# A change to a kernel

A Trainium2 kernel in raw Bass. Each change is traced through the code before it is run; then its result is given, and at the end why.

## The inputs

From the reference program:

~~~python
D_MODEL = 1024
BATCH = 1
SEQ = 256
DEPTH = 2
HEAD_DIM = 64
BLOCK = 128
LRU_WIDTH = D_MODEL // 2
LRU_BLOCKS = 8
LRU_BLOCK = LRU_WIDTH // LRU_BLOCKS
CONV_WIDTH = 4
LRU_C = 8.0
FOX_HEADS = (D_MODEL // 2) // HEAD_DIM
DIL_HEADS = (D_MODEL // 2) // HEAD_DIM
DIL_PATTERN = ((128, 1), (512, 4), (2048, 16))
SWA_Q_HEADS = (D_MODEL // 2) // HEAD_DIM
SWA_KV_HEADS = 2
SWA_WINDOW = 128
MEM_LEN = 256
XA_HEADS = 4
XA_HEAD_DIM = D_MODEL // XA_HEADS
D_FF = 4 * D_MODEL
ROPE_THETA = 10000.0
EPS = 1e-6
N_EVEN = (DEPTH + 1) // 2
N_ODD = DEPTH // 2
FOX_W = FOX_HEADS * HEAD_DIM
DIL_W = DIL_HEADS * HEAD_DIM
SWA_QW = SWA_Q_HEADS * HEAD_DIM
SWA_KW = SWA_KV_HEADS * HEAD_DIM
AB_IN = 2 * LRU_WIDTH + 3 * FOX_W + FOX_HEADS
AB_MIX = LRU_WIDTH + FOX_W
CD_IN = 3 * DIL_W + SWA_QW + 2 * SWA_KW
CD_MIX = DIL_W + SWA_QW
DEPTH_2 = 1
GRID_W = 64
N_Q_HEADS = 8
N_KV_HEADS = 2
ATTN_WIDTH = N_Q_HEADS * HEAD_DIM
KV_WIDTH = N_KV_HEADS * HEAD_DIM
Q_BLOCK = 128
DN_HEADS = 8
def setup_inputs(seed=0):
    out = dict(first_inputs(seed))
    for name, value in second_inputs(seed + 1).items():
        if name != "x":
            out[name + "_2"] = value
    return out
def setup_inputs(seed=0):
    import zlib
    import numpy as np
    out = dict(_drawn_inputs(seed))
    spreads = {}
    factors = {'lru_b_a': 8.0,
     'lru_b_i': 3.425,
     'cd_sink': 8.0,
     'xa_norm': 3.073,
     'b_ada_2': 5.005,
     'norm1_w_2': 3.358,
     'q_norm_w_2': 8.0,
     'k_norm_w_2': 8.0,
     'dn_norm_w_2': 7.719,
     'norm2_w_2': 3.332}
    for name, (base, spread) in spreads.items():
        noise = np.random.default_rng([zlib.crc32(name.encode()), seed]).standard_normal(out[name].shape)
        drawn = base * np.exp(spread * noise) if base else spread * noise
        out[name] = __import__('jax').numpy.asarray(drawn.astype(out[name].dtype))
    for name, factor in factors.items():
        out[name] = (out[name] * factor).astype(out[name].dtype)
    return out
~~~

## The kernel

This version passes the check below. Parts that the changes do not touch are left out, as marked.

~~~python
import itertools
import math
from contextlib import ExitStack
import numpy as np
import concourse.bass as bass
from concourse import mybir
F32 = mybir.dt.float32
ALU = mybir.AluOpType
ACT = mybir.ActivationFunctionType
AX = mybir.AxisListType
P = 128
S = 256
D = 1024
DC = D // P
# ... lines 15 to 17 left out
HD = 64
NE = 16
CAP = 2 * S // NE
EG = P // CAP
# ... lines 22 to 28 left out
NCOL = 0
# ... lines 30 to 38 left out
NCON = 0
# ... lines 40 to 134 left out
def program(nc, a, out, plan):
    ctx = ExitStack()
    with ctx:
        def sb(name, n):
            return ctx.enter_context(nc.sbuf_tensor(name, [P, n], F32))
        def sem(name):
            return ctx.enter_context(nc.semaphore(name))
        ring = sb("ring", SLOTS * UNIT)
        xTt, hTt, side = sb("xT", DC * S), sb("hT", DC * S), sb("side", 2080)
        cols, cons, small_w = sb("cols", NCOL), sb("cons", NCON), sb("small_w", 64 + 256 + 128)
# ... lines 145 to 155 left out
        def col(name, i=0, n=1):
            at = COLS[name][0] + i
            return cols[:, at:at + n]
# ... lines 159 to 165 left out
        xT, hT, memT = view(xTt, 0, DC, S), view(hTt, 0, DC, S), view(side, 0, DC, S)
        qT, kT, vt, yT = (view(arena, 2048 * i, *((2, 1024) if i == 2 else (DC, S))) for i in range(4))
        pr2, pr, pT = view(arena, 8192, 4, 2, S), view(arena, 9216, 2, 2, S), view(arena, 10240, 2, 512)
        sq, epsm = view(arena, 8192, DC, S), view(more, 1152, P)
# ... lines 170 to 235 left out
        NDENSE = len(units)
        NU = 6
        XSLOT = SLOTS + 4
        LSLOT, ASLOT, TSLOT, GSLOT, R0, R1 = ((GATES_AT - SLOTS + i) % SLOTS for i in range(SLOTS))
        slot_of = [u % SLOTS for u in range(GATES_AT)] + [R0, R1, R0, R1, R0, R1, LSLOT, R0]
        d_LT, d_AT, d_TT = (view(ring, i * UNIT, 2, 16, P) for i in (LSLOT, ASLOT, TSLOT))
        def last_in(slot, u):
            before = [v for v in range(u) if slot_of[v] == slot]
            return before[-1] if before else None
        def slot_at(i):
            return (ring, i * UNIT) if i < SLOTS else {SLOTS: (arena, 4096), SLOTS + 1: (arena, 0), XSLOT: (extra, 0)}[i]
        def halves_at(i):
            if i == SLOTS + 2:
                return (arena, 8192), (cons, LAST)
            t, at = slot_at(i)
            return (t, at), (t, at + UNIT // 2)
        def slot_ap(u):
            w, nr, ncol = units[u]
            if u == NDENSE + ONCE:
                return [t[:, at:at + n] for t, at, n in PIECES]
            if u == NDENSE + TWICE:
                return [t[:, at + i:at + i + 256] for t, at, n in QUARTERS for i in range(0, n, 256)]
            if u >= NDENSE:
                return [t[:, at:at + UNIT // 2] for t, at in halves_at(slot_of[u])]
            t, at = slot_at(slot_of[u])
            return t[:, at:at + (nr // P) * ncol].rearrange("p (c n) -> p c n", n=ncol)
        ESLOT = [XSLOT, ASLOT, TSLOT, SLOTS, R1, SLOTS + 1, LSLOT, R0, GSLOT, SLOTS + 2]
        ONCE = len(ESLOT)
        TWICE = ONCE + 1
        QUARTERS = ((arena, 11264, 1792), (more, 1024, 256), (rt, 0, 256), (small_w, 64, 256), (side, 1536, 512), (hTt, 1024, 1024))
        PIECES = (cons, DEAD, 1024), (xTt, 0, 2048), (more, 0, 1024)
        for e in range(NE):
            for j in range(NU):
                i = NU * e + j
                units.append((a["w_experts"][i], D, 512))
                slot_of.append(SLOTS + 3 if i == ONCE else SLOTS + 5 if i == TWICE else ESLOT[(i - (i > ONCE) - (i > TWICE)) % len(ESLOT)])
        nth = [slot_of[:u + 1].count(slot_of[u]) for u in range(len(units))]
        sga, sgd = view(ring, GSLOT * UNIT, DC, S), view(ring, GSLOT * UNIT + DC * S, DC, S)
        loaded = [sem(f"slot_loaded{i}") for i in range(SLOTS + 6)]
# ... lines 275 to 282 stand in the diff
        mw_ready, mh_ready = sem("mixer_weights_summed"), sem("mixer_rows_summed")
        m1_copied, mout_ready = sem("mixer_first_product_copied"), sem("mixer_blocks")
        mv_copied, mv_ready = sem("mixer_value_copied"), sem("mixer_values")
        q1_copied, out_ready, g16_ready = sem("cross_first_product_copied"), sem("cross_blocks"), sem("query_norm_scaled")
        vw_ready, vh_ready, vp_ready, v_ready = sem("value_weights_summed"), sem("memory_summed"), sem("value_copied"), sem("values")
        ws_ready, q_copied, q_ready = sem("weights_and_rows_summed"), sem("first_product_copied"), sem("quarters")
        norm_sq, h_ready = sem("norm_squares"), sem("h_ready")
        sum_ready, raw_ready, raw_act = sem("squares_summed"), sem("raw_rows"), sem("raw_rows_scalar")
        mn_ready = sem("mem_normed")
        pads, uc_ready, gin_ready, gth_ready = sem("pads_zeroed"), sem("u_convolved"), sem("gelu_inner"), sem("gelu_tanh")
        hb_ready, ly_ready, la_ready = sem("half_biases"), sem("lru_exponent"), sem("lru_decay")
        lw_ready, lx_ready, lru_out = sem("lru_ratio"), sem("lru_root"), sem("lru_out")
        sp_abs, sp_exp, f_ready = sem("softplus_abs"), sem("softplus_exp"), sem("forget_cumulated")
        rot_ready = sem("rotated")
        mx_ready, p_ready, pn_ready, pt_ready = sem("row_max"), sem("probs_raw"), sem("probs_scaled"), sem("probs_turned")
        hid_ready = sem("mlp_squared")
        us_ready, ut_ready = sem("up_weights_summed"), sem("up_rows_summed")
        p1_copied, pre_ready = sem("up_first_product_copied"), sem("up_blocks")
        c_tanh, c_ready, ada_ready = sem("c_tanh"), sem("c_silu"), sem("modulation_summed")
        c_stored, c_row_in = sem("c_stored"), sem("c_row_loaded")
        cin_ready, cv_ready, cvt_ready, cvs_ready = sem("conv_in"), sem("convolved"), sem("conv_tanh"), sem("conv_silu")
        l2_sq, l2_ready = sem("head_squares"), sem("head_normed")
        ba_th, g_ready, gc_ready, gx_ready = sem("beta_tanh"), sem("log_decay"), sem("cumulated"), sem("decay_rate")
        dd_ready, dec_ready, er_ready = sem("decay_diff"), sem("decay_exp"), sem("decay_row_exp")
        kg_ready, kd_ready, ekd_ready, ekx_ready = sem("decayed_kq"), sem("decayed_k_rows"), sem("tile_decay"), sem("tile_exp")
        dn_ready, dzt_ready = sem("delta_gated"), sem("dz_tanh")
        mg_ready = sem("merged")
        rt_mx, rt_e, aff_ready = sem("router_max"), sem("router_exp"), sem("affinity")
        raw_n1_ready, dk_scaled = sem("raw_rows_and_shift"), sem("dk_scaled")
        rt_root, sh_ready = sem("token_root"), sem("shift_times_router")
        sel_ready, P_ready, PG_ready = sem("selection"), sem("one_hot"), sem("one_hot_gated")
        eth_ready, eg_ready, hg_ready = sem("expert_tanh"), sem("expert_gate"), sem("expert_hidden")
        fin_dve, fin_act = sem("result_chunks_vector"), sem("result_chunks_scalar")
        last_part = [sem(f"last_unit_part{i}_loaded") for i in range(4)]
        dve_step, act_step = sem("dve_step"), sem("act_step")
        blocks_out, blocks_in, inv_out = sem("blocks_stored"), sem("blocks_loaded"), sem("inverses_stored")
        tc_in, tt_in, t64_in = sem("small_inverses_loaded"), sem("diagonals_loaded"), sem("wide_inverses_loaded")
        one_ready, tt_zero, t64_zero, solved = sem("identity"), sem("diagonals_zeroed"), sem("wide_zeroed"), sem("solved")
        inv_ready, s_zero = sem("head_roots_inverted"), sem("states_zeroed")
# ... lines 322 to 338 left out
        HALF = (slice(0, 4), slice(4, 8))
        TOK = (slice(0, P), slice(P, S))
# ... lines 341 to 352 left out
        def block_of(layer, which):
            rows_ = kT if which == "k" else qT
            at_ = 4 * (which != "q0")
            return [rows_[:, at_ + 2 * f:at_ + 2 * f + 2, TOK[t]] for t in range(TT) for f in range(2)]
# ... lines 357 to 393 left out
        def _(pe):
# ... lines 395 to 451 left out
            def norm_of_sum(tag, squares_=sq, b=None):
# ... lines 453 to 470 left out
            def norm(tag, sq=sq):
                ps = fill(f"norm_{tag}")
                for c in range(DC):
                    pe.wait_ge(norm_sq, 8 * NORMS.index(tag) + c + 1)
                    last = mm(ps[:, 0:S], ones, sq[:, c, :], c == 0, c == DC - 1)
# ... lines 476 to 671 left out
            def gate_up(e, between=None):
# ... lines 673 to 675 left out
                for m in range(4):
# ... lines 677 to 683 left out
                    rows_ = CAP * (e % EG)
                    for k in range(2):
                        for q in range(4):
                            last = mm(ps[quad(q), :], xe[m // 2][:, 2 * (m % 2) + k, rows_:rows_ + CAP], w[k][:, 512 * q:512 * q + 512],
# ... lines 688 to 715 left out
                            piece = w[4 * i + q] if u == NDENSE + TWICE else part[:, q, :]
                            last = mm(ps[quad(q), 0:S], hgT[:, f % 2, (f // 2) * CAP:(f // 2 + 1) * CAP], piece,
                                      f == 0, f == 7)
                    mark(last, f"dn{e}", m == 1, u)
            def combine(e):
                copied(pe, f"dn{e}", f"pg{e}")
                for q in range(4):
                    for c in range(2):
                        last = nc.tensor.matmul(pb[:, 4 + q, c * S:(c + 1) * S], yq[quad(q), c * P:(c + 1) * P],
                                                PGq[quad(q), :], start=False, stop=e == NE - 1, skip_group_check=True)
                    if e == NE - 1:
                        mark(last, f"sum{q}")
            def begin_sums():
                for q in range(4):
                    for c in range(2):
                        nc.tensor.matmul(pb[:, 4 + q, c * S:(c + 1) * S], ident, xT[:, 2 * q + c, :], start=c == 0, stop=False,
                                         skip_group_check=True)
                ps = fill("gt2_rows", 3)
                for q in range(4):
                    for c in range(2):
                        last = mm(ps[quad(q), c * P:(c + 1) * P], modc[:, 40 + 2 * q + c:41 + 2 * q + c].broadcast_to([P, CAP]), ident,
                                  True, True)
                mark(last, "gt2_rows")
            def first_unit():
                u = at[0]
                at[0] += 1
                w = slot_ap(u)
                ps = [fill(f"ab_u{b}") for b in range(2)]
                for k in range(DC):
                    if k % 2 == 0:
                        if k < 6:
                            pe.wait_ge(first_part[k // 2], 16)
                        else:
                            pe.wait_ge(loaded[slot_of[u]], 16)
                    pe.wait_ge(raw_x_ready, k + 1)
                    for b in range(2):
                        for j in range(2):
                            last = nc.tensor.matmul(ps[b][:, j * S:(j + 1) * S], w[:, k, (2 * b + j) * P:(2 * b + j + 1) * P], raw_x[:, k, :],
# ... lines 754 to 765 stand in the diff
            ps = fill("ab_f")
            for k in range(DC):
                ready(k)
                last = mm(ps[0:8, 0:S], w_f[:, k, :], hT[:, k, :], k == 0, k == DC - 1)
            mark(last, "ab_f")
            columns("ab_gate", hT)
            pe.wait_ge(lru_w_in, 16)
            pe.wait_ge(late_in, 16)
            for c in range(4):
                pe.wait_ge(uc_ready, c + 1)
                ps = fill(f"lr{c}")
                for j in range(2):
                    last = mm(ps[:, j * S:(j + 1) * S], lru_w[:, 4 * j + c, :], uc[:, c, :], True, True)
                mark(last, f"lr{c}")
            columns("ab_q", hT)
            columns("ab_k", hT)
            w, u = take()
            rows("ab_v", hT, w, u, 0, 512)
            def fox_ready():
                copied(pe, *(f"ab_{t}{i}" for t in "qk" for i in range(2)))
                pe.wait_ge(f_ready, 1)
            paired(FOX, {"fox": fox_ready}, between_fox, lead_fox, {"fox": lambda: copied(pe, "ab_v0", "ab_v1")})
            norm_of_sum("mem", hT, 4)
            copied(pe, "o6")
            project(7, final=True)
            def cross_columns(layer, which, banks, middle=None):
                w, u = take()
                cross_unit[layer, which] = u
                m = [view(t, 0, 4, S) for t in (lru_w_, rtp)] if which == "k" else [hT[:, HALF[b_], :] for b_ in range(2)]
                n = 3 * layer + THREE.index(which)
                ps = {}
                place = {"1": (0, 0), "2": (0, 0), "4": (0, 1), "5": (1, 0), "3": (1, 0), "6": (2, 0), "7": (2, 1)}
                lhs = {"1": w[:, HALF[0], FEAT[0]], "5": vw[0], "6": vw[1], "7": w[:, HALF[0], FEAT[1]], "4": vw[2],
                       "2": w[:, HALF[1], FEAT[0]], "3": w[:, HALF[1], FEAT[1]]}
                rhs = {"1": m[0][:, :, TOK[0]], "5": vh[0], "6": vh[1], "7": vh[2], "4": m[1][:, :, TOK[1]],
                       "2": m[1][:, :, TOK[0]], "3": vh[3]}
                for x in "1567423":
                    b, side_ = place[x]
# ... lines 804 to 826 left out
            def cross(layer):
# ... lines 828 to 830 left out
                for i in range(2):
# ... lines 832 to 835 left out
                    rows_ = {"11": lambda k: m[0][:, k, TOK[0]], "12": lambda k: m[1][:, k, TOK[0]], "22": lambda k: m[1][:, k, TOK[1]]}
                    rows_ |= {f"s{j + 1}": lambda k, j=j: vh[j][:, k, :] for j in range(4)}
# ... lines 838 to 840 left out
                    for n, (j, l, r, sums, weights) in enumerate((((0, 0), "11", "11", 0, 0), ((3, 1), "12", "21", 0, 0),
# ... lines 842 to 850 left out
                        for k in range(4):
                            last = nc.tensor.matmul(pv[j[0]][:, FEAT[j[1]]], rows_[l](k), cols_[r](k),
# ... lines 853 to 906 left out
            def mlp(layer):
# ... lines 908 to 913 left out
                for i in range(8):
# ... lines 915 to 918 left out
                    rows_ = {"11": lambda k: h[:, k, TOK[0]], "12": lambda k: h[:, 4 + k, TOK[0]], "22": lambda k: h[:, 4 + k, TOK[1]]}
                    rows_ |= {f"s{j + 1}": lambda k, j=j: hsum[j][:, k, :] for j in range(4)}
# ... lines 921 to 927 left out
                    for n in order:
# ... lines 929 to 935 left out
                        for k in range(4):
                            last = nc.tensor.matmul(pq[j[0]][:, FEAT[j[1]]], rows_[l](k), cols_[r](k),
# ... lines 938 to 987 left out
            def mixer_rows():
# ... lines 989 to 991 left out
                rows_ = {"11": hT[:, HALF[0], TOK[0]], "12": hT[:, HALF[1], TOK[0]], "22": hT[:, HALF[1], TOK[1]],
# ... lines 993 to 998 left out
                for n, (x, (b, side_), l, r, weights) in enumerate(products):
# ... lines 1000 to 1003 left out
                    for k in range(4):
                        last = nc.tensor.matmul(pv[b][:, FEAT[side_]], rows_[l][:, k, :], cols_[r][:, k, :],
# ... lines 1006 to 1034 left out
            def norms_of_last():
                sums = [fill("norm_final"), fill("norm_n1")]
                pe.wait_ge(sum_ready, SUMMED.index("final") + 1)
                mm(sums[0][:, 0:S], ones, sq[:, 0, :], True, False)
                mm(sums[1][:, 0:S], ones, raw(0), True, False)
                mm(sums[1][:, 0:S], epsm, sq[:, 0, :], False, False)
                pe.wait_ge(norm_sq, 8 * NORMS.index("final") + 16)
                mm(sums[1][:, 0:S], ones, raw(FINISHED[7]), False, False)
                mark(mm(sums[1][:, 0:S], epsm, sq[:, FINISHED[7], :], False, True), "norm_n1")
                mark(mm(sums[0][:, 0:S], ones, sq[:, FINISHED[7], :], False, True), "norm_final")
# ... lines 1045 to 1110 left out
            def decay_rows(p, banks):
                ps = [fill(f"gr{2 * p + e}", banks[e]) for e in range(2)]
                for d in range(2):
                    for e in range(2):
                        pick = HD * e + 8 * d + 2 * p + e
                        rows_ = slice(HD * e, HD * e + NE)
                        last = mm(ps[e][:, 2 * d * P:2 * (d + 1) * P], ident[rows_, pick:pick + 1].broadcast_to([NE, P]),
                                  decays[rows_, 2 * d * P:2 * (d + 1) * P], True, True)
# ... lines 1119 to 1173 left out
            def one(b, rows_, at, n, l, r):
                return mm(pb[rows_, b, at:at + n], l, r, True, True)
# ... lines 1176 to 1317 left out
            def token_sums(k):
                for t in range(TT):
                    last = nc.tensor.matmul(pb[:, 4, 32 + t:33 + t], sq[:, k, TOK[t]], ones[:, 0:1],
# ... lines 1321 to 1327 left out
            pe.wait_ge(norm_sq, 8 * NORMS.index("n2") + 8)
# ... lines 1329 to 1373 left out
                turn_gates(e)
                turn_hidden(e)
                down(e)
                combine(e)
        def full(eng, name):
            b, m, _ = fillings[name]
            eng.wait_ge(filled[b], m)
            return pb[:, b, :], freed[b]
        def pairs(ps):
            return ps.rearrange("p (a b) -> p a b", a=2)
        def fours(ps):
            return ps.rearrange("p (a b) -> p a b", a=4)
        @block.sync
        def _(sp):
            def row_blocks(t, d, b):
                return t[64 * d + 16 * b:64 * d + 16 * b + 16, :].rearrange("n (i c) -> i n c", i=NB)
            def store_blocks():
                copied(sp, "kk6", "kk7")
                for d in range(2):
                    for b in range(4):
                        sp.dma_start(row_blocks(blk_d, d, b), d_LT[rows_of(b), d, :, rows_of(b)]).then_inc(blocks_out, 16)
                sp.wait_ge(blocks_out, 128)
                sp.dma_start(s_A[0:HD, :], blk_d[0:HD, :]).then_inc(blocks_in, 16)
                sp.dma_start(s_L[HD:P, :], blk_d[HD:P, :]).then_inc(blocks_in, 16)
            def load_inverses():
                sp.wait_ge(solved, 1)
                sp.dma_start(inv_d, s_R).then_inc(inv_out, 16)
                sp.dma_start(invT_d, s_RT).then_inc(inv_out, 16)
                sp.wait_ge(inv_out, 32)
                for b in range(4):
                    sp.dma_start(Tc[rows_of(b), :, :], row_blocks((inv_d, invT_d)[b % 2], b % 2, b)).then_inc(tc_in, 16)
                sp.wait_ge(tt_zero, 1)
                for d in range(2):
                    for b in range(4):
                        sp.dma_start(d_TT[rows_of(b), d, :, rows_of(b)], row_blocks((invT_d, inv_d)[d], d, b)).then_inc(tt_in, 16)
                sp.wait_ge(t64_zero, 1)
                for b in range(4):
                    sp.dma_start(T64[rows_of(b), :, rows_of(b % 2)], row_blocks((inv_d, invT_d)[b // 2], b // 2, b)).then_inc(t64_in, 16)
            def load_quarters(places, at):
# ... lines 1413 to 1419 stand in the diff
                    sp.dma_start(lru_w_[:, :], a["lru_w"]).then_inc(lru_w_in, 16)
                    sp.dma_start(cons[:, EARLY:NCON], a["cons"][:, EARLY:NCON]).then_inc(late_in, 16)
                before = NDENSE - 1 if u == NDENSE + ESLOT.index(GSLOT) else last_in(slot_of[u], u)
                if u == 8:
                    sp.wait_ge(c_ready, 1)
                    sp.dma_start(c_d, csil).then_inc(c_stored, 16)
                    sp.wait_ge(c_stored, 16)
                if u == GATES_AT + 3:
                    load_inverses()
                if u == GATES_AT - 4:
                    sp.dma_start(extra[:, :], units[NDENSE][0]).then_inc(loaded[XSLOT], 16)
                if u == NDENSE:
                    continue
                if u == NDENSE - 2:
                    full(sp, "X6_10")
                    full(sp, "X6_11")
                if u == NDENSE + ESLOT.index(ASLOT):
                    for name in ("do00", "do01", "do10", "do11"):
                        full(sp, name)
                if u == NDENSE + ESLOT.index(SLOTS):
                    sp.wait_ge(dn_ready, 2)
                    load_quarters(QUARTERS[:4], 0)
                if before in ada_units:
                    sp.wait_ge(ada_ready, ada_units[before] + 1)
                elif before is not None:
                    b, m = unit_read[before]
                    sp.wait_ge(filled[b], m)
                if u == NDENSE + ESLOT.index(SLOTS + 2):
                    full(sp, "router")
                if u == NDENSE + TWICE:
                    full(sp, "h2_11")
                    load_quarters(QUARTERS[4:], sum(n for _, _, n in QUARTERS[:4]))
                    continue
                if u == NDENSE + ONCE:
                    at = 0
                    for (t, where, n), name in zip(PIECES, (None, "gt2_rows", "selT")):
                        if name is not None:
                            full(sp, name)
                        sp.dma_start(t[:, where:where + n], w[:, at:at + n]).then_inc(loaded[SLOTS + 3], 16)
                        at += n
                    continue
                if slot_of[u] == SLOTS + 2:
                    for i, half_ in enumerate(slot_ap(u)):
                        sp.dma_start(half_, w[:, i * UNIT // 2:(i + 1) * UNIT // 2]).then_inc(loaded[SLOTS + 2], 16)
                    continue
                t, at = slot_at(slot_of[u])
                n = nr // P * ncol
                if u == 0:
# ... lines 1468 to 1473 stand in the diff
                    for i in range(4):
                        part = slice(i * UNIT // 4, (i + 1) * UNIT // 4)
                        sp.dma_start(t[:, at:at + UNIT][:, part], w[:, part]).then_inc(last_part[i], 16)
                if before in (up_unit[0, 0], up_unit[1, 0]):
                    full(sp, "norm_mlp0" if before == up_unit[0, 0] else "norm_mlp1")
                    sp.dma_start(c_row, c_d.rearrange("p k -> (p k)").unsqueeze(0).broadcast_to([P, D])).then_inc(c_row_in, 16)
                if u == GATES_AT:
                    store_blocks()
            for i in range(2):
                sp.wait_ge(fin_dve, i + 1)
                sp.wait_ge(fin_act, i + 1)
                sp.dma_start(out.rearrange("(c p) t -> p c t", p=P)[:, 4 * i:4 * i + 4, :], hT[:, 4 * i:4 * i + 4, :]).then_inc(out_sent, 16)
            sp.wait_ge(out_sent, 32)
        @block.gpsimd
        def _(pool):
            b, done = product_done["mixer", "qd", "3"]
            pool.wait_ge(filled[b], done)
            pool.wait_ge(mn_ready, 9)
            for c in range(DC):
                nc.gpsimd.tensor_scalar(raw(c), memT[:, c, :], col("mem_norm1", c), None, ALU.mult).then_inc(mn_ready, 1)
            pool.wait_ge(pads, 2)
            nc.gpsimd.memset(s_R, 0.0).then_inc(one_ready, 1)
            pool.wait_ge(one_ready, 1)
            nc.gpsimd.memset(s_R[:, 0:NB * NB:NB + 1], 1.0).then_inc(one_ready, 1)
            b, m = unit_read[GATES_AT - 4]
            pool.wait_ge(filled[b], m)
            nc.gpsimd.memset(d_TT, 0.0).then_inc(tt_zero, 1)
            pool.wait_ge(tt_zero, 1)
            copied(pool, *(f"l2{r}" for r in range(4)))
            for h in range(8):
                r, c = half(h), h // 2
                copied(pool, f"gr{h}")
                if h:
                    pool.wait_ge(kg_ready, 2 * h)
                for d in range(2):
                    tok = slice(second(d) * P, (second(d) + 1) * P)
                    ins = nc.gpsimd.tensor_tensor(d_kg[r, 2 * c + d, :], cv[r, 4 + c, tok], d_qg[r, 2 * c + d, :], ALU.mult)
                ins.then_inc(kg_ready, 1)
# ... lines 1512 to 1528 left out
        def _(act):
            def fn(o, i, f, **kw):
                return nc.scalar.activation(o, i, f, **kw)
# ... lines 1532 to 1539 left out
            def squares(src, names=None, signal=None, base=0, dst=sq):
                for c in range(DC):
                    if names is not None:
                        copied(act, names[c])
                    if signal is not None:
                        act.wait_ge(signal, base + c + 1)
                    fn(dst[:, c, :], src[:, c, :], ACT.Square).then_inc(norm_sq, 1)
            def pair_squares(tag, gain=None):
                for i in range(4):
                    copied(act, f"{tag}{i // 2}_{i % 2}")
                    if gain is not None:
                        fn(raw(2 * i + 1), xT[:, 2 * i + 1, :], ACT.Copy, scale=gain(2 * i + 1)).then_inc(raw_act, 1)
                    fn(sq[:, 2 * i:2 * i + 2, :], xT[:, 2 * i:2 * i + 2, :], ACT.Square).then_inc(norm_sq, 2)
# ... lines 1553 to 1594 left out
                    if more_ is not None:
                        more_(i)
            def attention(stage, out_of, last_copy=None):
                h0, heads = FIRST_HEAD[stage], HEADS[stage]
                def exps(h):
                    n = h0 + h
                    e = n % 2
                    act.wait_ge(mx_ready, n + 1)
                    ps, free = full(act, f"s{n}")
                    for qb in range(2):
                        ins = fn(pr[:, e, qb, :], pairs(ps)[:, qb, :], ACT.Exp, bias=nmx[:, e, qb:qb + 1],
                                 accum_out=den[:, e, qb:qb + 1])
                    ins.then_inc(free, 1)
                exps(0)
                exps(1)
                last_copy()
                for h in range(heads):
                    if 0 < h < heads - 1:
                        exps(h + 1)
                    copy(f"t{h0 + h}", pT[:, (h0 + h) % 2, :])
                    copy(f"o{h0 + h}", yT[:, 2 * h:2 * h + 2, :], pairs)
            def grouped_attention():
                h0 = FIRST_HEAD["gqa"]
                def exps(p):
                    for e in range(2):
                        n = h0 + 2 * p + e
                        probs, bias, total = grouped(p, e)
                        act.wait_ge(mx_ready, n + 1)
                        ps, free = full(act, f"s{n}")
                        for qb in range(2):
                            ins = fn(probs[:, qb, :], pairs(ps)[:, qb, :], ACT.Exp, bias=bias[:, qb:qb + 1], accum_out=total[:, qb:qb + 1])
                        ins.then_inc(free, 1)
                exps(0)
                for p in range(4):
                    for e in range(2):
                        copy(f"t{h0 + 2 * p + e}", pT[:, e, :])
                    if p < 3:
                        exps(p + 1)
# ... lines 1633 to 1645 stand in the diff
            fn(csil, col("c", 0, 8), ACT.Tanh, scale=0.5).then_inc(c_tanh, 1)
            act.wait_ge(sp_abs, 2)
            fn(fz[1], fz[0], ACT.Exp, scale=-1.0).then_inc(sp_exp, 1)
            for i in range(2):
                copy(f"ab_gate{i}", gt[:, 2 * i:2 * i + 2, :], pairs)
            act.wait_ge(hb_ready, 1)
            for c in range(4):
                ps, free = full(act, f"lr{c}")
                fn(l_r[:, c, :], ps[:, 0:S], ACT.Tanh, scale=0.5, bias=hba[:, c:c + 1])
                fn(l_i[:, c, :], ps[:, S:2 * S], ACT.Tanh, scale=0.5, bias=hbi[:, c:c + 1]).then_inc(free, 1)
            copy("ab_q0", qT[:, 0:2, :], pairs, 0.125)
            act.wait_ge(gin_ready, 1)
            fn(l_g, l_g, ACT.Tanh, scale=math.sqrt(2.0 / math.pi)).then_inc(gth_ready, 1)
            act.wait_ge(ly_ready, 4)
            fn(l_a, l_r, ACT.Exp, scale=-1.0)
            fn(l_r, l_r, ACT.Tanh).then_inc(la_ready, 1)
            copy("ab_q1", qT[:, 2:4, :], pairs, 0.125)
            act.wait_ge(lw_ready, 1)
            fn(l_r, l_r, ACT.Sqrt, scale=0.5).then_inc(lx_ready, 1)
            fn(warm, eps, ACT.Exp)
            for i in range(2):
                copy(f"ab_k{i}", kT[:, 2 * i:2 * i + 2, :], pairs)
            for t in range(TT):
                copy(f"ab_v{t}", vt[:, t, 0:512])
            def mem_squares(i):
                if i in (1, 2):
                    act.wait_ge(mem_in, 16)
                    c = 4 * i - 4
                    fn(hT[:, c:c + 4, :], memT[:, c:c + 4, :], ACT.Square).then_inc(norm_sq, 4)
            act.wait_ge(lru_out, 4)
            act.dma_start(memT, a["memT"].rearrange("(c p) t -> p c t", p=P)).then_inc(mem_in, 16)
            paired(FOX, lambda c: yT[:, 4 + c, :], mem_squares)
            def first_block(layer, which):
                b, m = product_done["cross", layer, which, "1"]
                act.wait_ge(filled[b], m)
                fn(block_of(layer, which)[1], pairs(pb[:, b, :])[:, 0, :].rearrange("p (f t) -> p f t", f=2), ACT.Copy).then_inc(q1_copied, 1)
            def last_block(layer, which):
                b, _, use = fillings[f"x{which}{layer}_0"]
# ... lines 1684 to 1702 left out
            def up_squares(layer, i):
# ... lines 1704 to 1716 left out
                def square(z, f, t):
                    fn(hid[:, 4 * i + 2 * f:4 * i + 2 * f + 2, TOK[t]], pairs(z), ACT.Square).then_inc(hid_ready, 1)
# ... lines 1719 to 1732 left out
            def mlp(layer):
                pair_squares(f"xo{layer}_", lambda c: col(f"mlp_norm{layer}", c))
                root(f"mlp{layer}")
                for n in range(2):
                    copied(act, f"up{layer}_0_{n}")
                    fn(hid[:, 2 * n:2 * n + 2, :], pairs(hrelu[:, n, :]), ACT.Square).then_inc(hid_ready, 1)
                for i in range(1, 8):
                    up_squares(layer, i)
                for i in range(2):
# ... lines 1742 to 1747 left out
                    for c in FINISHED[4 * i:4 * i + 4]:
                        copied(act, f"dn{layer}_{c // 4}_{c % 4}")
                        if layer == 0:
                            fn(raw(c), xT[:, c, :], ACT.Copy, scale=col("cd_norm", c)).then_inc(raw_act, 1)
                            fn(sq[:, c, :], xT[:, c, :], ACT.Square).then_inc(norm_sq, 1)
                        else:
                            fn(sq[:, c, :], xT[:, c, :], ACT.Square)
                            fn(raw(c), xT[:, c, :], ACT.Square, scale=col("final_norm", c)).then_inc(norm_sq, 2)
# ... lines 1756 to 1796 left out
            def head_squares(dst, src_):
                fn(dst, src_, ACT.Square).then_inc(l2_sq, 1)
# ... lines 1799 to 1825 left out
            for e in range(2):
                rows_ = slice(HD * e, HD * e + NE)
                ins = fn(decays[rows_, :], ps[rows_, :], ACT.Copy)
# ... lines 1829 to 1898 left out
            squares(xT, residual("wo"))
# ... lines 1900 to 1933 left out
        def _(dve):
# ... lines 1935 to 1945 left out
            def norm(tag, gain, dst=None, signal=None):
                invert(tag)
                for c in range(DC):
                    V.scalar_tensor_tensor((hT if dst is None else dst)[:, c, :], xT[:, c, :], gain(c), rs[:, :],
                                           ALU.mult, ALU.mult).then_inc(h_ready if signal is None else signal, 1)
            def shifted_norm(tag, gain):
                invert(tag)
                for c in range(DC):
                    V.scalar_tensor_tensor(hT[:, c, :], xT[:, c, :], gain[:, c:c + 1], rs[:, :], ALU.mult, ALU.mult
                                           ).then_inc(hs_ready, 1)
            def add(tag, gain=None):
                for i in range(4):
                    name = f"{tag}{i // 2}_{i % 2}"
                    ps, free = full(dve, name)
                    V.tensor_tensor(xT[:, 2 * i:2 * i + 2, :], xT[:, 2 * i:2 * i + 2, :], pairs(ps), ALU.add).then_inc(free, 1)
                    if gain is not None:
                        copied(dve, name)
                        V.tensor_scalar(raw(2 * i), xT[:, 2 * i, :], gain(2 * i), None, ALU.mult).then_inc(raw_ready, 1)
            def sum_pairs(tag):
                base = 8 * NORMS.index(tag)
                for i in range(1, 4):
                    dve.wait_ge(norm_sq, base + 2 * i + 2)
                    link(V.tensor_tensor(sq[:, 0:2, :], sq[:, 0:2, :], sq[:, 2 * i:2 * i + 2, :], ALU.add))
                V.tensor_tensor(sq[:, 0, :], sq[:, 0, :], sq[:, 1, :], ALU.add).then_inc(sum_ready, 1)
# ... lines 1970 to 2008 left out
                if more_ is not None:
                    more_()
            def grouped_attention(between):
                h0 = FIRST_HEAD["gqa"]
                for p in range(4):
                    for e in range(2):
                        n = h0 + 2 * p + e
                        ps, free = full(dve, f"s{n}")
                        V.tensor_reduce(grouped(p, e)[1], pairs(ps), AX.X, ALU.max, negate=True).then_inc(mx_ready, 1)
                    between(2 * p)
                    for e in range(2):
                        probs, _, total = grouped(p, e)
                        copied(dve, f"s{h0 + 2 * p + e}")
                        link(V.reciprocal(total, total))
                        for qb in range(2):
                            ins = V.tensor_scalar(probs[:, qb, :], probs[:, qb, :], total[:, qb:qb + 1], None, ALU.mult)
                        ins.then_inc(pn_ready, 1)
                    between(2 * p + 1)
            def attention(stage, between=None):
                h0, heads = FIRST_HEAD[stage], HEADS[stage]
                def row_max(h):
                    n = h0 + h
                    ps, free = full(dve, f"s{n}")
                    V.tensor_reduce(nmx[:, n % 2, :], pairs(ps), AX.X, ALU.max, negate=True).then_inc(mx_ready, 1)
                def scale(h):
                    n = h0 + h
                    e = n % 2
                    copied(dve, f"s{n}")
                    link(V.reciprocal(den[:, e, :], den[:, e, :]))
                    for qb in range(2):
                        ins = V.tensor_scalar(pr[:, e, qb, :], pr[:, e, qb, :], den[:, e, qb:qb + 1], None, ALU.mult)
                    ins.then_inc(pn_ready, 1)
                row_max(0)
                for h in range(heads):
                    if h + 1 < heads:
                        row_max(h + 1)
                    scale(h)
                    if between is not None:
# ... lines 2047 to 2055 stand in the diff
            link(V.tensor_scalar(sp_t[3], col("lam", 0, 4), -1.0, None, ALU.mult))
            V.scalar_tensor_tensor(sp_t[0], sp_t[3], -1.0, sp_t[3], ALU.mult, ALU.max).then_inc(sp_abs, 1)
            V.memset(eps2, EPS * EPS)
            V.memset(up[:, :, 0:3], 0.0).then_inc(pads, 1)
            V.tensor_scalar(hba, col("b_a", 0, 4), 0.5, None, ALU.mult)
            V.tensor_scalar(hbi, col("b_i", 0, 4), 0.5, None, ALU.mult).then_inc(hb_ready, 1)
            V.tensor_scalar(wq8, col("q_norm"), 0.125, None, ALU.mult)
            norm("ab", lambda c: col("ab_norm", c))
            dve.wait_ge(c_tanh, 1)
            link(V.scalar_tensor_tensor(csil, csil, 1.0, col("c", 0, 8), ALU.add, ALU.mult))
            V.tensor_scalar(csil, csil, 0.5, None, ALU.mult).then_inc(c_ready, 1)
            log1p(sp_t, 1, c4, sp_t[3])
            link(V.tensor_scalar(c4, c4, 4.0, None, ALU.mult))
            for i in range(2):
                ps, free = full(dve, f"ab_u{i}")
                dve.wait_ge(pads, 1)
                V.tensor_tensor(up[:, 2 * i:2 * i + 2, 3:3 + S], pairs(ps), by_rstd(2), ALU.mult).then_inc(free, 1)
            ps, free = full(dve, "ab_f")
            V.tensor_scalar(fz[3], ps[0:8, 0:S], col("fox_b")[0:8, :], -1.0, ALU.add, ALU.mult).then_inc(free, 1)
            copied(dve, "ab_f")
            V.scalar_tensor_tensor(fz[0], fz[3], -1.0, fz[3], ALU.mult, ALU.max).then_inc(sp_abs, 1)
            for c in range(4):
                copied(dve, f"ab_u{c // 2}")
                link(V.tensor_scalar(uc[:, c, :], up[:, c, 0:S], col("conv_w", c), col("conv_b", c), ALU.mult, ALU.add))
                for j in range(1, 4):
                    ins = V.scalar_tensor_tensor(uc[:, c, :], up[:, c, j:j + S], col("conv_w", 4 * j + c), uc[:, c, :],
                                                 ALU.mult, ALU.add)
                    if j < 3:
                        link(ins)
                ins.then_inc(uc_ready, 1)
            log1p(fz, 2, fy[0], fz[3])
            link(V.memset(cc, 0.0))
            link(V.tensor_tensor_scan(cc[0:8, :], fy[0], fy[0], 0.0, ALU.add, ALU.max))
            V.tensor_copy(cc[64:72, :], cc[0:8, :]).then_inc(f_ready, 1)
            dve.wait_ge(late_in, 16)
            for i in range(4):
                full(dve, f"lr{i}")
            copied(dve, "ab_gate0", "ab_gate1")
            link(V.tensor_tensor(l_g, gt, gt, ALU.mult))
# ... lines 2095 to 2112 left out
            def sum_memory():
                dve.wait_ge(norm_sq, 8 * NORMS.index("mem") + 8)
# ... lines 2115 to 2319 left out
            def mlp(layer):
# ... lines 2321 to 2357 left out
                for at, c in enumerate(FINISHED):
# ... lines 2359 to 2363 left out
                    V.tensor_tensor(xT[:, c, :], xT[:, c, :], ps[:, 0:S], ALU.add).then_inc(free, 1)
# ... lines 2365 to 2371 left out
                    V.tensor_scalar(raw_n1[:, c, 0:S], xT[:, c, :], gg[:, c:c + 1], None, ALU.mult).then_inc(raw_n1_ready, 1)
# ... lines 2373 to 2429 left out
            def add_both(at):
                c = FINISHED[at]
                dve.wait_ge(norm_sq, 8 * NORMS.index("final") + 2 * at + 2)
                for first_, other in ((sq[:, 0, :], sq[:, c, :]), (raw(0), raw(c))):
# ... lines 2434 to 2438 left out
            def add_square(at):
                c = FINISHED[at]
                dve.wait_ge(norm_sq, 8 * NORMS.index("cd") + at + 1)
                ins = V.tensor_tensor(sq[:, 0, :], sq[:, 0, :], sq[:, c, :], ALU.add)
# ... lines 2443 to 2583 left out
            for c in range(DC):
                V.scalar_tensor_tensor(hT[:, c, :], xT[:, c, :], gg[:, c:c + 1], rs[:, :], ALU.mult, ALU.mult).then_inc(hs_ready, 1)
# ... lines 2586 to 2593 left out
            for c in range(DC):
                V.scalar_tensor_tensor(xT[:, c, :], xT[:, c, :], col("final_norm", c), raw(1), ALU.mult, ALU.mult)
# ... lines 2596 to 2779 left out
            for i in range(4):
                ps, free = full(dve, f"wo{i // 2}_{i % 2}")
                for j in range(2):
                    c = 2 * i + j
                    ins = V.scalar_tensor_tensor(xT[:, c, :], ps[:, j * S:(j + 1) * S], hgt1[:, c:c + 1], xT[:, c, :],
# ... lines 2785 to 2787 left out
                for c in (2 * i, 2 * i + 1):
                    V.tensor_scalar(hT[:, c, :], xT[:, c, :], g2s[:, c:c + 1], None, ALU.mult).then_inc(h_ready, 1)
                if i < 3:
                    dve.wait_ge(norm_sq, 8 * NORMS.index("n2") + 2 * i + 2)
                    if i:
                        link(V.tensor_tensor(sq[:, 0:2, :], sq[:, 0:2, :], sq[:, 2 * i:2 * i + 2, :], ALU.add))
                    if i == 2:
                        V.tensor_tensor(sq[:, 0, :], sq[:, 0, :], sq[:, 1, :], ALU.add).then_inc(sum_ready, 1)
# ... lines 2796 to 2855 left out
def kernel(**inputs):
# ... lines 2857 to 2886 left out
    arrays = {
        "xT": np.ascontiguousarray(a["x"][0].T), "memT": np.ascontiguousarray(a["mem"][0].T),
        "cols": np.ascontiguousarray(np.concatenate([packed[n] for n in COLS], axis=1)),
# ... lines 2890 to 2919 left out
~~~

## The check

Each version is built for the chip and then run in the instruction-level simulator with its race detector on. The run must end, and the outputs must be finite and agree with the reference within bounds. A version can fail by a data race, a semaphore race, a deadlock, NaN or inf, wrong values, a read of memory that it has not written, or a refusal by the build. The simulator fills memory that was never written with NaN and refuses most reads of bytes that still belong to an earlier tile.

## Change 1, to the kernel above

~~~diff
--- before.py
+++ after.py
@@ -275,8 +275,8 @@
         filled = [sem(f"bank_filled{i}") for i in range(8)]
         freed = [sem(f"bank_freed{i}") for i in range(8)]
         small_w_in, filler_ready = sem("small_weights_loaded"), sem("filler_rows")
-        small_in, late_in, lru_w_in = sem("small_loaded"), sem("constants_loaded"), sem("lru_w_loaded")
-        x_in, mem_in, out_sent = sem("x_loaded"), sem("mem_loaded"), sem("out_sent")
+        cols_in, small_in, late_in, lru_w_in = sem("columns_loaded"), sem("small_loaded"), sem("constants_loaded"), sem("lru_w_loaded")
+        x_in, mem_in, out_sent = [sem(f"x_part{i}_loaded") for i in range(4)], sem("mem_loaded"), sem("out_sent")
         hs_ready, raw_x_ready = sem("h_scaled"), sem("first_raw_rows")
         first_part = [sem(f"first_unit_part{i}_loaded") for i in range(3)]
         zq_ready, swapped = sem("queries_scaled"), sem("halves_swapped")
@@ -754,12 +754,12 @@
                                                     start=k == 0 and j == 0, stop=k == DC - 1, skip_group_check=True)
                         if k == DC - 1:
                             mark(last, f"ab_u{b}", u=u if b else None)
-                    if k == 2:
+                    if k == 5:
                         norm_of_sum("ab")
             pe.wait_ge(filler_ready, 1)
-            for i in range(20):
+            for i in range(14):
                 nc.tensor.matmul(pb[:, 3, 0:P], epsm, epsm, start=True, stop=True)
-            pe.wait_ge(small_in, 32)
+            pe.wait_ge(small_in, 16)
             first_unit()
             ready = chunk_wait(h_ready)
             pe.wait_ge(small_w_in, 16)
@@ -1413,7 +1413,11 @@
                 for t, where, n in places:
                     sp.dma_start(t[:, where:where + n], units[NDENSE + TWICE][0][:, at:at + n]).then_inc(loaded[SLOTS + 5], 16)
                     at += n
-            sp.dma_start(xT, a["xT"].rearrange("(c p) t -> p c t", p=P)).then_inc(x_in, 16)
+            def load_x(i):
+                rows_ = a["xT"].rearrange("(c p) t -> p c t", p=P)
+                sp.dma_start(xT[:, 2 * i:2 * i + 2, :], rows_[:, 2 * i:2 * i + 2, :]).then_inc(x_in[i], 16)
+            sp.dma_start(cols[:, :], a["cols"]).then_inc(cols_in, 16)
+            load_x(0)
             for u in range(len(units)):
                 w, nr, ncol = units[u]
                 if u == 2:
@@ -1468,6 +1472,8 @@
                     for i in range(4):
                         part = slice(i * UNIT // 4, (i + 1) * UNIT // 4)
                         sp.dma_start(t[:, at:at + UNIT][:, part], w[:, part]).then_inc(first_part[i] if i < 3 else loaded[slot_of[u]], 16)
+                        if i < 3:
+                            load_x(i + 1)
                 elif u < len(units) - 1:
                     sp.dma_start(t[:, at:at + n], w[:, 0:n]).then_inc(loaded[slot_of[u]], 16)
                 else:
@@ -1633,13 +1639,15 @@
                     gates(3 + p)
                     copy(f"o{h0 + 2 * p}", gaT[:, p, :], lambda ps: ps[:, 0:S])
             act.dma_start(cons[:, 0:EARLY], a["cons"][:, 0:EARLY]).then_inc(small_in, 16)
-            act.dma_start(cols[:, :], a["cols"]).then_inc(small_in, 16)
             act.dma_start(small_w[:, :], a["small_w"]).then_inc(small_w_in, 16)
             act.wait_ge(filler_ready, 1)
             fn(warm, epsm[:, 0:1], ACT.Sqrt)
-            act.wait_ge(x_in, 16)
-            squares(xT)
-            act.wait_ge(small_in, 32)
+            for c in range(DC):
+                if c % 2 == 0:
+                    act.wait_ge(x_in[c // 2], 16)
+                fn(sq[:, c, :], xT[:, c, :], ACT.Square).then_inc(norm_sq, 1)
+            act.wait_ge(small_in, 16)
+            act.wait_ge(cols_in, 16)
             root("ab")
             act.wait_ge(sp_abs, 1)
             fn(sp_t[1], sp_t[0], ACT.Exp, scale=-1.0).then_inc(sp_exp, 1)
@@ -2047,9 +2055,10 @@
                         between(h)
             masked = [0]
             V.memset(epsm, EPS).then_inc(filler_ready, 1)
-            dve.wait_ge(small_in, 32)
-            dve.wait_ge(x_in, 16)
+            dve.wait_ge(cols_in, 16)
             for c in range(DC):
+                if c % 2 == 0:
+                    dve.wait_ge(x_in[c // 2], 16)
                 V.tensor_scalar(raw_x[:, c, :], xT[:, c, :], col("ab_norm", c), None, ALU.mult).then_inc(raw_x_ready, 1)
             sum_pairs("ab")
             V.tensor_scalar(g16, cols[:, COLS["xa_norm0"][0]:COLS["xa_norm0"][0] + 16], 1.0 / 16, None, ALU.mult).then_inc(g16_ready, 1)
~~~

### Trace

1. The hunks, in order.
 - Semaphores: `cols_in` is new, and `x_in` becomes a list of four.
 - PE: `norm_of_sum("ab")` moves from k == 2 to k == 5 in `first_unit`; filler matmuls into bank 3 drop from 20 to 14; the `small_in` wait goes from 32 to 16.
 - SP: the single xT load becomes `load_x(i)` on chunks 2i and 2i+1, each with its own `x_in[i]`; `cols` is loaded here on `cols_in`.
 - SP, unit 0: after parts 0, 1 and 2, `load_x(1)`, `load_x(2)` and `load_x(3)` are issued.
 - ACT: the `cols` load is removed; squares are written inline with a wait per chunk pair; then come waits on `small_in` 16 and `cols_in` 16.
 - DVE: the `small_in` 32 and `x_in` waits become `cols_in` 16 plus `x_in[c // 2]` at even c.

2. Semaphore budget. Four more are created. The Trainium skill gives 256 per NeuronCore. The printed lists, with SLOTS = 6 from the six-name unpack, come to about 146: 12 loaded, 16 bank semaphores, 3 first parts, 4 last parts and the named ones. Lines 322 to 338 are not printed. The names "columns_loaded" and "x_part0_loaded" to "x_part3_loaded" clash with no printed name.

3. x loads. Trip i = 0: `xT[:, 0:2, :]`, increment 16 on `x_in[0]`, before the unit loop. In unit 0, i = 0 gives chunks 2:4 on `x_in[1]`, i = 1 gives 4:6 on `x_in[2]`, and i = 2 gives 6:8 on `x_in[3]`; i = 3 is excluded by `if i < 3`. All eight chunks are covered, once each. Both sides have the shape [128, 2, 256], and the DRAM view is the same rearrange, sliced. The partition dimension stays first, as the skill requires of SBUF-side patterns.
 Could a wait of 16 be met by another DMA? The skill warns that DMAs in flight sharing a semaphore can fill each other's count. Here each `x_in[i]` has exactly one DMA, so 16 means that pair has landed. The same holds for `cols_in` and, with its second DMA removed, for `small_in`.

4. SP names and blocking. `rows_` is local to `load_x`; `t`, `at` and `part` of the unit loop are untouched by the call, because `load_x` assigns none of them. At u = 0 `before` is None, so no wait precedes these loads. Nothing on SP blocks before `load_x(3)`.

5. ACT squares. c = 0 waits `x_in[0]`, c = 2 waits `x_in[1]`, c = 4 `x_in[2]`, c = 6 `x_in[3]`; odd chunks use the same pair. Each square writes `sq[:, c, :]` and increments `norm_sq` by 1, reaching 8, the same as `squares(xT)` produced. Destination and count are unchanged.
 ACT then waits for `small_in` 16 and `cols_in` 16 before `root("ab")` and before its first printed cols read, `col("c", 0, 8)`. `fn(warm, epsm[:, 0:1], ACT.Sqrt)` reads only what DVE memset, behind `filler_ready`.

6. DVE. `cols_in` is waited before `col("ab_norm", c)`; chunk pairs are waited at c = 0, 2, 4, 6. `sum_pairs("ab")` waits for `norm_sq` base + 4, 6, 8; with "ab" at base 0, ACT supplies 8 in order. Its in-place add touches `sq[:, 0:2, :]` and reads pairs already signalled.
 Does DVE now read `cons` without an order, having dropped `small_in`? Its printed operations before the norm are the `raw_x` products, the `sq` sums, `g16` from cols, `sp_t` from `lam`, memsets, and `hba`, `hbi` and `wq8` from cols. None touches `cons`. Then `norm("ab")` calls `invert("ab")`, whose body is left out, but `rs` depends on PE's norm product, and PE issues that product after its own `small_in` wait. `full(dve, "ab_u0")` brings the same order visibly: PE marks it after the wait. Reads of `cons[:, 0:EARLY]` from there on are ordered transitively.

7. PE and the lowered wait. `small_in` 16 now means `cons[:, 0:EARLY]` has landed, the only DMA left on it. Waiting 32 would have hung; 16 is right. Does PE need cols directly? `first_unit` reads `w`, `raw_x` and later `ones` and `sq`. `raw_x_ready` is raised by DVE after `cols_in`, so PE is ordered after cols anyway. Pool's `col("mem_norm1", c)` comes after `filled` and `mn_ready`, long after both engines' cols waits.

8. Moving the norm to k == 5. Could this make a cycle? PE reaches it after `first_part[0]`, `[1]`, `[2]` (k = 0, 2, 4) and `raw_x_ready` 6. Inside, the `norm_of_sum` body is partly left out; it reads the sum in `sq`. DVE raises `sum_ready` after eight `raw_x` products and `norm_sq` 8. DVE waits on `cols_in`, `x_in` and ACT squares up to there; ACT waits on `x_in` and `filler_ready`; SP waits on nothing. ACT's `root` waits for PE, but after all its squares. Later, ACT's `sp_abs` 1 comes from DVE before `norm("ab")`. No engine before the norm waits for something after it, so there is no cycle.

9. Bank order. Both `ab_u` banks are filled at the start of `first_unit`, the norm fill follows and then `ab_f`; the sequence of `fill` calls is the same at k == 2 or k == 5. Both `ab_u` groups are open across the norm either way, so its bank must be another one; `first_mm` clears bits only in its own bank, per the skill. At k = 6 and 7 PE continues in the `ab_u` banks while ACT may read the norm bank: different banks.
 Could a buffer be reused too early? Products k = 3 to 5 now precede the norm, so everything DVE and ACT do after it, such as writing `hT`, comes later relative to the `raw_x` reads. That ordering is stronger. What k = 3 to 5 need is `raw_x_ready` and the weight part, both still waited.

10. Filler count. Matmuls into bank 3 have no semaphore and read `epsm` after `filler_ready`. Fourteen or twenty alter no count, and later PE fills follow in PE order.

11. Unprinted users. Any wait left on `x_in` as a single semaphore, or on `small_in` at 32, would break. All printed uses are converted; nothing printed points to another.

12. Weighing. No fault has been found. The riskiest new access is the read of `xT` per pair by ACT and DVE while later pairs are in flight; `act.wait_ge(x_in[c // 2], 16)` and `dve.wait_ge(x_in[c // 2], 16)` close it, with one DMA per semaphore. DVE's lost wait on `cons` is closed through PE's `small_in` wait. The forecast is a pass, with the remaining doubt in the left-out lines.

Verdict before the run: it passes the check (chance of passing: 90 in 100).

### Result

The version passed the check. It also gave the right result on a Trainium2 chip.

## Why change 1 passed

A near version failed with a semaphore race:

~~~text
SemaphoreRace: DVE (I-8358) waits for semaphore $134 x_loaded >= 16, which can be met by SP (I-6630) (incremented it to 16) and also by SP (I-6636) (incremented it to 64): on hardware the wait may pass after either.
~~~

From that version to this one:

~~~diff
--- before.py
+++ after.py
@@ -277,5 +277,5 @@
         small_w_in, filler_ready = sem("small_weights_loaded"), sem("filler_rows")
         cols_in, small_in, late_in, lru_w_in = sem("columns_loaded"), sem("small_loaded"), sem("constants_loaded"), sem("lru_w_loaded")
-        x_in, mem_in, out_sent = sem("x_loaded"), sem("mem_loaded"), sem("out_sent")
+        x_in, mem_in, out_sent = [sem(f"x_part{i}_loaded") for i in range(4)], sem("mem_loaded"), sem("out_sent")
         hs_ready, raw_x_ready = sem("h_scaled"), sem("first_raw_rows")
         first_part = [sem(f"first_unit_part{i}_loaded") for i in range(3)]
@@ -1416,5 +1416,5 @@
             def load_x(i):
                 rows_ = a["xT"].rearrange("(c p) t -> p c t", p=P)
-                sp.dma_start(xT[:, 2 * i:2 * i + 2, :], rows_[:, 2 * i:2 * i + 2, :]).then_inc(x_in, 16)
+                sp.dma_start(xT[:, 2 * i:2 * i + 2, :], rows_[:, 2 * i:2 * i + 2, :]).then_inc(x_in[i], 16)
             sp.dma_start(cols[:, :], a["cols"]).then_inc(cols_in, 16)
             load_x(0)
@@ -1645,5 +1645,5 @@
             for c in range(DC):
                 if c % 2 == 0:
-                    act.wait_ge(x_in, 8 * c + 16)
+                    act.wait_ge(x_in[c // 2], 16)
                 fn(sq[:, c, :], xT[:, c, :], ACT.Square).then_inc(norm_sq, 1)
             act.wait_ge(small_in, 16)
@@ -2059,5 +2059,5 @@
             for c in range(DC):
                 if c % 2 == 0:
-                    dve.wait_ge(x_in, 8 * c + 16)
+                    dve.wait_ge(x_in[c // 2], 16)
                 V.tensor_scalar(raw_x[:, c, :], xT[:, c, :], col("ab_norm", c), None, ALU.mult).then_inc(raw_x_ready, 1)
             sum_pairs("ab")
~~~

The easiest place to break is the split of one x load into four that are in flight together. `load_x(0)` to `load_x(3)` are issued on SP with no wait between them, while ACT and DVE start on chunks 0 and 1 before the others land.

The near version put all four on one semaphore and waited `8 * c + 16`: 16, 32, 48, 64. Its message says the wait `x_loaded >= 16` can be met by SP I-6630 (to 16) and by I-6636 (to 64). These are likely `load_x(0)` and `load_x(3)`; the message gives instruction ids, not lines. Nothing makes the first load land before the last, so a count of 16 does not name chunks 0 and 1.

The rule is in the message, and the Trainium skill's DMA page gives the hardware ground: a copy's engines finish independently, so two DMAs sharing a semaphore can fill each other's count. No chip run of the near version is shown.

Here `.then_inc(x_in[i], 16)` gives each load its own semaphore, and `act.wait_ge(x_in[c // 2], 16)` and `dve.wait_ge(x_in[c // 2], 16)` wait for the full count of the single DMA that writes that pair. `cols_in` likewise has one DMA, and `small_in` keeps one after its wait drops to 16.

The trace in hindsight. Step 3 decided it: one DMA per `x_in[i]`, so 16 means that pair has landed, and it named the shared-count hazard that the near version hit. Step 2's "about 146" is the count of the printed lists before the change; with the four new semaphores they give 150. Step 6 leaned on the unprinted `invert` body and step 8 on the partly unprinted `norm_of_sum`; step 11 could see only printed uses of `x_in` and `small_in`. The pass settles, for this build and simulator, that the moved norm makes no deadlock and that no unprinted wait breaks. The correct chip result is one run's evidence.

To carry over. When one load is split into several DMAs in flight together and a consumer starts on one part before all have landed, check that each part has its own semaphore and that every consumer waits for the full 16 of the part it reads, rather than for rising counts on one shared semaphore.
